# A change to a kernel

A Trainium2 kernel in Tile. Each change is traced through the code before it is run; then its result is given, and at the end why.

## The inputs

From the reference program:

~~~python
D_MODEL = 1024
BATCH = 1
SEQ = 256
DEPTH = 2
D_MIX = D_MODEL
CONV_CH = D_MIX // 2
SGU_CH = D_MIX - CONV_CH
CONV_GROUPS = 8
SGU_HEADS = 4
SGU_HEAD_DIM = SGU_CH // SGU_HEADS
CONV_WIDTH = 31
CHUNK = 128
D_IN = 2 * CONV_CH + 2 * SGU_CH
D_FF = 2816
N_EXPERTS = 8
TOP_K = 2
N_DENSE = (DEPTH + 1) // 2
N_MOE = DEPTH // 2
EPS = 1e-6
kernel_name = "hybrid_conv_gmlp_moe_block"
_drawn_inputs = setup_inputs
def setup_inputs(seed: int = 0) -> dict:
    key = jax.random.key(seed)
    ks = jax.random.split(key, 24)
    nrm = lambda k, shp, s: jax.random.normal(k, shp, jnp.float32) * s
    L = DEPTH
    return {
        "x": nrm(ks[0], (BATCH, SEQ, D_MODEL), 1.0),
        "norm_mix": 1.0 + nrm(ks[1], (L, D_MODEL), 0.05),
        "w_in": nrm(ks[2], (L, D_MODEL, D_IN), D_MODEL ** -0.5),
        "conv_w": nrm(ks[3], (L, CONV_WIDTH, 1, CONV_CH), CONV_WIDTH ** -0.5),
        "conv_b": nrm(ks[4], (L, CONV_CH), 0.02),
        "conv_ng": 1.0 + nrm(ks[5], (L, CONV_CH), 0.05),
        "conv_nb": nrm(ks[6], (L, CONV_CH), 0.02),
        "sgu_ng": 1.0 + nrm(ks[7], (L, SGU_CH), 0.05),
        "sgu_nb": nrm(ks[8], (L, SGU_CH), 0.02),
        "sgu_w": nrm(ks[9], (L, SGU_HEADS, CHUNK, CHUNK), CHUNK ** -0.5),
        "sgu_b": 1.0 + nrm(ks[10], (L, SGU_HEADS, CHUNK), 0.1),
        "w_out": nrm(ks[11], (L, D_MIX, D_MODEL), D_MIX ** -0.5),
        "norm_ffn": 1.0 + nrm(ks[12], (L, D_MODEL), 0.05),
        "ffn_wg": nrm(ks[13], (N_DENSE, D_MODEL, D_FF), D_MODEL ** -0.5),
        "ffn_wu": nrm(ks[14], (N_DENSE, D_MODEL, D_FF), D_MODEL ** -0.5),
        "ffn_wd": nrm(ks[15], (N_DENSE, D_FF, D_MODEL), D_FF ** -0.5),
        "moe_router": nrm(ks[16], (N_MOE, D_MODEL, N_EXPERTS), D_MODEL ** -0.5),
        "moe_wg": nrm(ks[17], (N_MOE, N_EXPERTS, D_MODEL, D_FF), D_MODEL ** -0.5),
        "moe_wu": nrm(ks[18], (N_MOE, N_EXPERTS, D_MODEL, D_FF), D_MODEL ** -0.5),
        "moe_wd": nrm(ks[19], (N_MOE, N_EXPERTS, D_FF, D_MODEL), D_FF ** -0.5),
        "norm_final": 1.0 + nrm(ks[20], (D_MODEL,), 0.05),
    }
def setup_inputs(seed=0):
    import zlib
    import numpy as np
    out = dict(_drawn_inputs(seed))
    spreads = {}
    factors = {'conv_nb': 3.632, 'sgu_nb': 3.929}
    for name, (base, spread) in spreads.items():
        noise = np.random.default_rng([zlib.crc32(name.encode()), seed]).standard_normal(out[name].shape)
        drawn = base * np.exp(spread * noise) if base else spread * noise
        out[name] = __import__('jax').numpy.asarray(drawn.astype(out[name].dtype))
    for name, factor in factors.items():
        out[name] = (out[name] * factor).astype(out[name].dtype)
    return out
~~~

## The kernel

This version passes the check below. Parts that the changes do not touch are left out, as marked.

~~~python
from contextlib import ExitStack
import concourse.bass as bass
import concourse.tile as tile
from concourse import mybir
from concourse._compat import with_exitstack
F32 = mybir.dt.float32
F32R = mybir.dt.float32r
I32 = mybir.dt.int32
AF = mybir.ActivationFunctionType
OP = mybir.AluOpType
AX = mybir.AxisListType
PSUM = bass.MemoryType.PSUM
P = 128
S = 256
NT = 2
D = 1024
KD = D // P
# ... lines 18 to 22 left out
KF = FF // P
E = 8
EPS = 1e-6
CHUNKS = [(0, 512), (512, 512), (1024, 512), (1536, 512), (2048, 512), (2560, 256)]
# ... lines 27 to 39 left out
):
    nc = tc.nc
    V = nc.vector
    A = nc.scalar
    G = nc.gpsimd
    T = nc.tensor
    consts = ctx.enter_context(tc.tile_pool(name="consts", bufs=1))
    rawp = ctx.enter_context(tc.tile_pool(name="raw", bufs=RAW_BUFS))
    splitp = ctx.enter_context(tc.tile_pool(name="split", bufs=SPLIT_BUFS))
    mmp = ctx.enter_context(tc.tile_pool(name="mm", bufs=6, space=PSUM))
    trp = ctx.enter_context(tc.tile_pool(name="tr", bufs=2, space=PSUM))
    xs = consts.tile([P, NT, D], F32, name="xs")
    xv = x[0].rearrange("(t p) d -> p t d", p=P)
    for t in range(NT):
        nc.sync.dma_start(xs[:, t], xv[:, t])
    def mm_tile(name):
        return mmp.tile([P, 512], F32, name=name, tag="mm")
    def tr_tile(name="ptr"):
        return trp.tile([P, 512], F32, name=name, tag="tr")
    units = []
    def col_units(w, c0, n, native=()):
        wv = w.rearrange("(k p) f -> p k f", p=P)
        per = 2048 // n
        ids = []
        for k0 in range(0, KD, per):
            for h in ((2,) if k0 // per in native else (0, 1)):
                ids.append(len(units))
                units.append((wv[:, k0:k0 + per, c0:c0 + n], h, n))
        return ids
    def row_units(w, k0, k1, native=False):
        wv = w.rearrange("(k p) f -> p k f", p=P)
        ids = []
        for k in range(k0, k1, 2):
            for h in ((2,) if native else (0, 1)):
                ids.append(len(units))
                units.append((wv[:, k:k + 2, :], h, D))
        return ids
    plan = {}
    for l in range(2):
        for hf in range(2):
            plan[l, "gate", hf] = col_units(w_in[l], 512 + hf * 256, 256, NATIVE[f"gate{hf}"])
            plan[l, "a", hf] = col_units(w_in[l], hf * 256, 256, NATIVE[f"a{hf}"])
        for nm, c0 in (("v", 1536), ("u", 1024)):
            plan[l, nm] = col_units(w_in[l], c0, 512, NATIVE[nm])
        plan[l, "og"] = row_units(w_out[l], 4, 8, True)
        plan[l, "oc"] = row_units(w_out[l], 0, 4, True)
        if l == 0:
            for ci, (c0, n) in enumerate(CHUNKS):
                plan["fg", ci] = col_units(ffn_wg[0], c0, n)
                plan["fu", ci] = col_units(ffn_wu[0], c0, n)
            plan["fd"] = row_units(ffn_wd[0], 0, KF)
    for e in range(E):
        for ci, (c0, n) in enumerate(CHUNKS):
            plan["mg", e, ci] = col_units(moe_wg[0, e], c0, n)
            plan["mu", e, ci] = col_units(moe_wu[0, e], c0, n)
        plan["md", e] = row_units(moe_wd[0, e], 0, KF)
    st = dict(next=0, raw=None)
    ready = {}
    def unit_next():
        i = st["next"]
        st["next"] += 1
        ap, h, n = units[i]
        if h != 1:
            st["raw"] = rawp.tile([P, 2048], F32, name="wraw")
            nc.sync.dma_start(st["raw"].rearrange("p (k f) -> p k f", f=n), ap)
        if h == 2:
            ready[i] = (st["raw"], None)
            return
        src = st["raw"][:, h * 1024:(h + 1) * 1024]
        hi = splitp.tile([P, 1024], F32R, name="whi")
        lo = splitp.tile([P, 1024], F32R, name="wlo")
        A.activation(hi, src, AF.Copy)
        V.tensor_sub(lo, src, hi.bitcast(F32))
        ready[i] = (hi, lo)
    def unit(i):
        while st["next"] <= min(i + AHEAD, len(units) - 1):
            unit_next()
        return ready.pop(i)
    bg = []
    def pump(n):
        for _ in range(min(n, len(bg))):
            bg.pop(0)()
    def passes(bank, n, w, lo, xs_, c, t, first, last):
        sl = slice(t * P, (t + 1) * P)
        if lo is None:
            T.matmul(bank, xs_[2][:, c, sl], w, start=first, stop=last)
        else:
            T.matmul(bank, xs_[0][:, c, sl], w, start=first, stop=False)
            T.matmul(bank, xs_[0][:, c, sl], lo, start=False, stop=False)
            T.matmul(bank, xs_[1][:, c, sl], w, start=False, stop=last)
    def proj(ids, n, xs_, banks, pumps=0):
        k = 0
        for i in ids:
            hi, lo = unit(i)
            for q in range((2048 if lo is None else 1024) // n):
                for t, b in enumerate(banks):
                    ws = slice(q * n, (q + 1) * n)
                    passes(b[:, :n], n, hi[:, ws], None if lo is None else lo[:, ws], xs_, k, t, k == 0, k == KD - 1)
                k += 1
            pump(pumps)
    def down(ids, k0, as_, banks, first, last, pumps=0):
        k = k0
        for j, i in enumerate(ids):
            hi, lo = unit(i)
            nq = 2 if lo is None else 1
# ... lines 145 to 160 stand in the diff
    G.memset(ident, 0.0)
    G.affine_select(out=ident, in_=ident, compare_op=OP.not_equal, fill=1.0, base=0,
                    pattern=[[-1, P]], channel_multiplier=1)
    trim = consts.tile([P, P], F32, name="trim")
    G.memset(trim, 1.0)
    G.affine_select(out=trim, in_=trim, compare_op=OP.is_ge, fill=0.0, base=0,
                    pattern=[[1, P]], channel_multiplier=-1)
    ones = consts.tile([P, P], F32, name="ones")
    G.memset(ones, 1.0)
    blk = consts.tile([P, P], F32, name="blk")
    G.memset(blk, 0.0)
    G.memset(blk[0:64, 0:64], 1.0 / 64)
    G.memset(blk[64:128, 64:128], 1.0 / 64)
    cen = consts.tile([P, P], F32, name="cen")
    V.tensor_sub(cen, ident, blk)
    setup = tc.alloc_tile_pool(name="setup", bufs=1)
    rows = setup.tile([64, P], F32, name="rows")
    nc.scalar.dma_start(rows[0:16], norm_mix.rearrange("l (k p) -> (l k) p", p=P))
    nc.scalar.dma_start(rows[16:32], norm_ffn.rearrange("l (k p) -> (l k) p", p=P))
    nc.scalar.dma_start(rows[32:40], conv_b.rearrange("l (k p) -> (l k) p", p=P))
    nc.scalar.dma_start(rows[40:48], conv_ng.rearrange("l (k p) -> (l k) p", p=P))
    nc.scalar.dma_start(rows[48:56], conv_nb.rearrange("l (k p) -> (l k) p", p=P))
    nc.scalar.dma_start(rows[56:64], sgu_b.rearrange("l h t -> (l h) t"))
    crow = setup.tile([W * NC4, 2, P], F32, name="crow")
    nc.scalar.dma_start(crow, conv_w.rearrange("l w o (k p) -> (w o k) l p", p=P))
    vt = consts.tile([P, 64], F32, name="vt")
    cwt = consts.tile([P, 2, W * NC4], F32, name="cwt")
    ps = tr_tile()
    T.transpose(ps[:, :64], rows, ident[:64, :64])
    for l in range(2):
        T.transpose(ps[:, 64 + 128 * l:64 + 128 * l + W * NC4], crow[:, l], ident[:W * NC4, :W * NC4])
    A.activation(vt, ps[:, :64], AF.Copy)
    for l in range(2):
        A.activation(cwt[:, l], ps[:, 64 + 128 * l:64 + 128 * l + W * NC4], AF.Copy)
    setup.release()
    gfin = consts.tile([P, D], F32, name="gfin")
    nc.scalar.dma_start(gfin, bass.AP(tensor=norm_final.tensor, offset=norm_final.offset, ap=[[0, P], [1, D]]))
    smallp = ctx.enter_context(tc.tile_pool(name="small", bufs=2))
    def rsqrt(o, v, n):
        t = smallp.tile([P, 16], I32, name="rs_t")
        y = smallp.tile([P, 16], F32, name="rs_y")
        z = smallp.tile([P, 16], F32, name="rs_z")
        t, y, z = t[:, :n], y[:, :n], z[:, :n]
        V.tensor_scalar(t, v.bitcast(I32), 1, None, op0=OP.logical_shift_right)
        V.tensor_scalar(y.bitcast(I32), t, -1.0, float(0x5F3759DF), op0=OP.mult, op1=OP.add)
        for i in range(3):
            V.tensor_tensor(z, y, y, op=OP.mult)
            V.scalar_tensor_tensor(z, z, -0.5, v, op0=OP.mult, op1=OP.mult)
            V.scalar_tensor_tensor(o if i == 2 else y, z, 1.5, y, op0=OP.add, op1=OP.mult)
    def rms(pool):
        sq = pool.tile([P, D], F32, name="sq_scr", tag="scr")
        ms = smallp.tile([P, NT], F32, name="ms")
        va = smallp.tile([P, NT], F32, name="rms_v")
        r = smallp.tile([P, NT], F32, name="rstd")
        for t in range(NT):
            A.activation(sq, xs[:, t], AF.Square, accum_out=ms[:, t:t + 1])
        V.tensor_scalar(va, ms, 1.0 / D, EPS, op0=OP.mult, op1=OP.add)
        rsqrt(r, va, NT)
        return r
    def transpose_pair(src, k2):
        ps = tr_tile()
        for q in range(2):
            for t in range(NT):
                T.transpose(ps[:, q * S + t * P:q * S + (t + 1) * P], src[:, t, (2 * k2 + q) * P:(2 * k2 + q + 1) * P], ident)
        return ps
    def x_transposed(pool, g0, full):
        xh = pool.tile([P, KD, S], F32R, name="xh")
        xl = pool.tile([P, KD, S], F32R, name="xl")
        xf = pool.tile([P, KD, S], F32, name="xf") if full else None
        for k2 in range(KD // 2):
            ps = transpose_pair(xs, k2)
            for q in range(2):
                k = k2 * 2 + q
                g = vt[:, g0 + k:g0 + k + 1]
                src = ps[:, q * S:(q + 1) * S]
                A.activation(xh[:, k], src, AF.Copy, scale=g)
                V.scalar_tensor_tensor(xl[:, k], src, g, xh[:, k].bitcast(F32), op0=OP.mult, op1=OP.subtract)
                if full:
                    A.activation(xf[:, k], src, AF.Copy, scale=g)
        return xh, xl, xf
    def split_ps(h, l, ps):
        A.activation(h, ps, AF.Copy)
        V.tensor_sub(l, ps, h.bitcast(F32))
    def mixer(l):
        with ExitStack() as c2:
            pool = c2.enter_context(tc.tile_pool(name=f"mix{l}", bufs=1))
            xt = x_transposed(pool, 8 * l, True)
            r = rms(pool)
# ... lines 249 to 252 left out
            for i, g in enumerate((sgu_ng, sgu_nb)):
                nc.scalar.dma_start(sgb[:, i], bass.AP(tensor=g.tensor, offset=g.offset + l * C, ap=[[0, P], [1, C]]))
            cpad = pool.tile([P, NC4, PAD + S], F32, name="cpad")
            G.memset(cpad[:, :, :PAD], 0.0)
# ... lines 257 to 260 left out
            acc = pool.tile([P, NC4, S], F32, name="acc")
            xc = pool.tile([P, NC4, S], F32, name="xc")
            sqc = pool.tile([P, NC4, S], F32, name="sqc", tag="scr")
            y = pool.tile([P, KD, S], F32, name="y")
            def taps(cc, w):
                on_act = w > 0 and w <= ACT_TAPS
                def f():
                    col = w * NC4 + cc
                    if on_act:
                        pr = pool.tile([P, 2, S], F32, name="pr", bufs=2)
                        for q in range(2):
                            A.activation(pr[:, q], cpad[:, cc + q, w:w + S], AF.Copy, scale=cwt[:, l, col + q:col + q + 1])
                        V.tensor_tensor(acc[:, cc:cc + 2], acc[:, cc:cc + 2], pr, op=OP.add)
                        return
                    for q in range(2):
                        c = cc + q
                        wv = cwt[:, l, col + q:col + q + 1]
                        src = cpad[:, c, w:w + S]
                        if w == 0:
                            V.tensor_scalar(acc[:, c], src, wv, vt[:, 32 + 4 * l + c:33 + 4 * l + c], op0=OP.mult, op1=OP.add)
                        else:
                            V.scalar_tensor_tensor(acc[:, c], src, wv, acc[:, c], op0=OP.mult, op1=OP.add)
                return f
            def conv_norm(c0, m):
                def f():
                    n = 4 * m
                    for c in range(c0, c0 + m):
                        ps = tr_tile("pcen")
                        T.matmul(ps[:, :S], cen, acc[:, c], start=True, stop=True)
                        A.activation(sqc[:, c], ps[:, :S], AF.Square)
                        A.activation(xc[:, c], ps[:, :S], AF.Copy)
                    ps = tr_tile("pvar")
                    for q in range(m):
                        for t in range(NT):
                            o = q * 4 + t * 2
                            T.matmul(ps[:, o:o + 2], sqc[:, c0 + q, t * P:(t + 1) * P], blk[:, 0:128:64], start=True, stop=True)
                    va = smallp.tile([P, 8], F32, name="cvar")
                    rs = smallp.tile([P, 8], F32, name="crs")
                    V.tensor_scalar(va[:, :n], ps[:, :n], EPS, None, op0=OP.add)
                    rsqrt(rs[:, :n], va[:, :n], n)
                    rb = smallp.tile([P, 8, 64], F32, name="crb", bufs=1)
                    A.activation(rb[:, :n], rs[:, :n, None].to_broadcast([P, n, 64]), AF.Copy)
                    ps = tr_tile("prb")
                    for q in range(m):
                        for t in range(NT):
                            o = q * 4 + t * 2
                            T.transpose(ps[:, q * S + t * P:q * S + (t + 1) * P], rb[:, o:o + 2], ident)
                    V.tensor_tensor(xc[:, c0:c0 + m], xc[:, c0:c0 + m], ps[:, :m * S].rearrange("p (c s) -> p c s", c=m), op=OP.mult)
                    for c in range(c0, c0 + m):
                        i = 4 * l + c
                        A.activation(y[:, c], xc[:, c], AF.Silu, scale=vt[:, 40 + i:41 + i], bias=vt[:, 48 + i:49 + i])
                return f
            for hf in range(2):
                cs = slice(hf * 256, (hf + 1) * 256)
                bk = [mm_tile("zg") for _ in range(NT)]
                proj(plan[l, "gate", hf], 256, xt, bk, pumps=PUMPS["g1"])
                for t in range(NT):
                    A.activation(sig[:, t, cs], bk[t][:, :256], AF.Sigmoid, scale=r[:, t:t + 1])
                bk = [mm_tile("za") for _ in range(NT)]
                proj(plan[l, "a", hf], 256, xt, bk, pumps=PUMPS["a1"])
                for t in range(NT):
                    V.scalar_tensor_tensor(cg[:, t, cs], bk[t][:, :256], r[:, t:t + 1], sig[:, t, cs], op0=OP.mult, op1=OP.mult)
                ps = transpose_pair(cg, hf)
                A.activation(cpad[:, 2 * hf:2 * hf + 2, PAD:], ps.rearrange("p (c s) -> p c s", c=2), AF.Copy)
                bg.extend(taps(2 * hf, w) for w in range(W))
                bg.append(conv_norm(2 * hf, 2))
            bk = [mm_tile("zv") for _ in range(NT)]
            proj(plan[l, "v"], 512, xt, bk, pumps=PUMPS["v"])
            for t in range(NT):
                A.activation(v[:, t], bk[t], AF.Gelu, scale=r[:, t:t + 1])
            ps = tr_tile()
            for h in range(4):
                T.transpose(ps[:, h * P:(h + 1) * P], swr[:, h], ident)
            V.tensor_tensor(wst, ps.rearrange("p (h t) -> p h t", h=4),
                            trim[:, None, :].to_broadcast([P, 4, P]), op=OP.mult)
            st6 = smallp.tile([P, 8, 6], F32, name="st6")
            mv = smallp.tile([P, 8, 2], F32, name="mv")
            for i in range(8):
                t, h = divmod(i, 4)
                V.bn_stats(st6[:, i], v[:, t, h * P:(h + 1) * P])
                V.bn_aggr(mv[:, i], st6[:, i])
            va = smallp.tile([P, 8], F32, name="vva")
            rv = smallp.tile([P, 8], F32, name="rv")
            nb = smallp.tile([P, 8], F32, name="nb")
            V.tensor_scalar(va, mv[:, :, 1], EPS, None, op0=OP.add)
            rsqrt(rv, va, 8)
            V.scalar_tensor_tensor(nb, mv[:, :, 0], -1.0, rv, op0=OP.mult, op1=OP.mult)
            for i in range(8):
                t, h = divmod(i, 4)
                A.activation(v[:, t, h * P:(h + 1) * P], v[:, t, h * P:(h + 1) * P], AF.Identity,
                             scale=rv[:, i:i + 1], bias=nb[:, i:i + 1])
            for i in range(2):
                V.tensor_tensor(v, v, sgb[:, i, None, :].to_broadcast([P, NT, C]), op=(OP.mult, OP.add)[i])
            bk = [mm_tile("zu") for _ in range(NT)]
            proj(plan[l, "u"], 512, xt, bk, pumps=PUMPS["u"])
            for t in range(NT):
                A.activation(u[:, t], bk[t], AF.Gelu, scale=r[:, t:t + 1])
            for t in range(NT):
                sp = mm_tile("sp")
                for h in range(4):
                    T.matmul(sp[:, h * P:(h + 1) * P], wst[:, h], v[:, t, h * P:(h + 1) * P], start=True, stop=True)
                for h in range(4):
                    sl = slice(h * P, (h + 1) * P)
                    V.scalar_tensor_tensor(u[:, t, sl], sp[:, sl], vt[:, 56 + 4 * l + h:57 + 4 * l + h], u[:, t, sl],
                                           op0=OP.add, op1=OP.mult)
            for c2_ in range(2):
                ps = transpose_pair(u, c2_)
                A.activation(y[:, 4 + c2_ * 2:6 + c2_ * 2], ps.rearrange("p (c s) -> p c s", c=2), AF.Copy)
            bk = [[mm_tile("wo") for _ in range(2)] for _ in range(NT)]
            down(plan[l, "og"], 4, (None, None, y), bk, True, False, pumps=PUMPS["og"])
            pump(len(bg))
            down(plan[l, "oc"], 0, (None, None, y), bk, False, True)
            for h in range(2):
                for t in range(NT):
# ... lines 375 to 381 stand in the diff
        else:
            A.activation(sg[:, :n], pg[:, :n], AF.Silu, scale=g_scale)
            V.scalar_tensor_tensor(sg[:, :n], pu[:, :n], g_scale, sg[:, :n], op0=OP.mult, op1=OP.mult)
        return sg
    def dense():
        with ExitStack() as c2:
            pool = c2.enter_context(tc.tile_pool(name="ffn", bufs=1))
            xt = x_transposed(pool, 16, False)
            r = rms(pool)
            ah = pool.tile([P, KF, S], F32R, name="ah")
            al = pool.tile([P, KF, S], F32R, name="al")
            def transposes(ci, sgs):
                c0, n = CHUNKS[ci]
                for j2 in range(n // 256):
                    ps = tr_tile()
                    for q in range(2):
                        for t in range(NT):
                            o = j2 * 256 + q * P
                            T.transpose(ps[:, q * S + t * P:q * S + (t + 1) * P], sgs[t][:, o:o + P], ident)
                    k = c0 // P + j2 * 2
                    split_ps(ah[:, k:k + 2], al[:, k:k + 2], ps.rearrange("p (c s) -> p c s", c=2))
            pend = None
            for ci, (c0, n) in enumerate(CHUNKS):
                pg = [mm_tile("pg") for _ in range(NT)]
                proj(plan["fg", ci], n, xt, pg)
                if pend is not None:
                    transposes(*pend)
                pu = [mm_tile("pu") for _ in range(NT)]
                proj(plan["fu", ci], n, xt, pu)
                pend = (ci, [act_unit(pool, n, pg[t], pu[t], r[:, t:t + 1], "sg") for t in range(NT)])
            bk = [[mm_tile("pd") for _ in range(2)] for _ in range(NT)]
            ids = plan["fd"]
            down(ids[:4], 0, (ah, al), bk, True, False)
            transposes(*pend)
            down(ids[4:], 4, (ah, al), bk, False, True)
            for h in range(2):
                for t in range(NT):
                    sl = slice(h * 512, (h + 1) * 512)
                    V.tensor_tensor(xs[:, t, sl], xs[:, t, sl], bk[t][h], op=OP.add)
    def moe():
        with ExitStack() as c2:
# ... lines 423 to 429 stand in the diff
            cint = pool.tile([P, 1], I32, name="cint")
            pool = tc.alloc_tile_pool(name="route", bufs=1)
            gffn = pool.tile([P, D], F32, name="gffn")
# ... lines 433 to 439 stand in the diff
                            pattern=[[1, E], [-1, E]], channel_multiplier=0)
            trs = pool.tile([P, P], F32, name="trs")
# ... lines 442 to 495 stand in the diff
            V.tensor_reduce(l12[:, 0], sc, axis=AX.X, op=OP.add)
            V.tensor_tensor(sc, lg, top2, op=OP.mult)
# ... lines 498 to 503 stand in the diff
            V.tensor_scalar(g12[:, 1], dl, -0.5, 0.5, op0=OP.mult, op1=OP.add)
            for t in range(NT):
                V.tensor_scalar(gate[:, t], top1[:, t], g12[:, 0, t:t + 1], None, op0=OP.mult)
                V.scalar_tensor_tensor(gate[:, t], top2[:, t], g12[:, 1, t:t + 1], gate[:, t], op0=OP.mult, op1=OP.add)
            pc = tr_tile("pcnt")
            for t in range(NT):
                T.matmul(pc[:, 0:E], ones, sel[:, t], start=(t == 0), stop=(t == NT - 1))
            cmax = pool.tile([P, 1], F32, name="cmax")
            V.tensor_reduce(cmax, pc[:, :E], axis=AX.X, op=OP.max)
# ... lines 513 to 536 stand in the diff
            al = pool.tile([P, KF, P], F32R, name="mal")
            def transposes(ci, sg):
                c0, n = CHUNKS[ci]
                m = n // P
                ps = tr_tile()
                for q in range(m):
# ... lines 543 to 590 stand in the diff
                ready.clear()
                st.update(next=0)
                ex = []
                for e in range(E):
# ... lines 595 to 626 stand in the diff
def kernel(**inputs):
    import numpy as _np
    import concourse.bacc as _bacc
    from concourse.bass_utils import run_bass_kernel_spmd as _run
    nc = _bacc.Bacc("TRN2", target_bir_lowering=False, num_devices=1)
    arrays, args = {}, []
    for name in _INS:
        a = _np.ascontiguousarray(inputs[name])
        arrays[f"in_{name}_dram"] = a
        args.append(nc.dram_tensor(f"in_{name}_dram", a.shape, mybir.dt.from_np(a.dtype), kind="ExternalInput").ap())
    for i, (shape, dtype) in enumerate(_OUTS):
        args.append(nc.dram_tensor(f"out_{i}_dram", shape, mybir.dt.from_np(_np.dtype(dtype)), kind="ExternalOutput").ap())
    with tile.TileContext(nc) as tc:
        hybrid_trunk(tc, *args)
    r = _run(nc, [arrays], core_ids=[0])
    return r.results[0]["out_0_dram"]
~~~

## The check

Each version is built for the chip and then run in the instruction-level simulator with its race detector on. The run must end, and the outputs must be finite and agree with the reference within bounds. A version can fail by a data race, a semaphore race, a deadlock, NaN or inf, wrong values, a read of memory that it has not written, or a refusal by the build. The simulator fills memory that was never written with NaN and refuses most reads of bytes that still belong to an earlier tile. Tile gives a tile its slot at its first write; tiles of one tag take their slots in the order in which the code first writes them, while other ready work may be reordered; a deadlock over slots is found when the kernel is built. The race detector takes semaphore waits and drains, with what follows from them, as order. Queue order serves between TensorE's matmuls and transposes, except in the row-tile case below; on another engine it does not order a compute instruction's write after an earlier compute instruction's read, whatever the distance. It also counts as data races, when nothing orders them, two engines on one PSUM bank and 32-partition quadrant, reads included; two matmuls from different row tiles of one tiling mode into one bank and quadrant; and two Pool instructions in which different Q7 cores both read or both write the same 16 partitions, the cores being counted from each operand's start partition. A wait on an engine's compute instruction covers its earlier compute instructions. Most reads of SBUF or PSUM bytes last written under another tensor's name are refused, padding included.

## Change 1, to the kernel above

~~~diff
--- before.py
+++ after.py
@@ -145,16 +145,17 @@
             for q in range(nq):
                 f = first and j == 0 and q == 0
                 z = last and j == len(ids) - 1 and q == nq - 1
-                for t in range(len(banks)):
-                    sl = slice(t * P, (t + 1) * P)
-                    if lo is None:
-                        seq = ((hi, as_[2][:, k, sl]),)
-                    else:
-                        seq = ((hi, as_[0][:, k, sl]), (lo, as_[0][:, k, sl]), (hi, as_[1][:, k, sl]))
-                    for pi, (w, s) in enumerate(seq):
-                        for h in range(2):
-                            o = q * D + h * 512
-                            T.matmul(banks[t][h], s, w[:, o:o + 512], start=(f and pi == 0), stop=(z and pi == len(seq) - 1))
+                for hs in (((0,), (1,)) if z else ((0, 1),)):
+                    for t in range(len(banks)):
+                        sl = slice(t * P, (t + 1) * P)
+                        if lo is None:
+                            seq = ((hi, as_[2][:, k, sl]),)
+                        else:
+                            seq = ((hi, as_[0][:, k, sl]), (lo, as_[0][:, k, sl]), (hi, as_[1][:, k, sl]))
+                        for pi, (w, s) in enumerate(seq):
+                            for h in hs:
+                                o = q * D + h * 512
+                                T.matmul(banks[t][h], s, w[:, o:o + 512], start=(f and pi == 0), stop=(z and pi == len(seq) - 1))
                 k += 1
             pump(pumps)
     ident = consts.tile([P, P], F32, name="ident")
@@ -375,7 +376,7 @@
                     sl = slice(h * 512, (h + 1) * 512)
                     V.tensor_tensor(xs[:, t, sl], xs[:, t, sl], bk[t][h], op=OP.add)
     def act_unit(pool, n, pg, pu, g_scale, name):
-        sg = pool.tile([P, 512], F32, name=name, bufs=4)
+        sg = pool.tile([P, 512], F32, name=name, tag="msg", bufs=4)
         if g_scale is None:
             A.activation(sg[:, :n], pg[:, :n], AF.Silu)
             V.tensor_tensor(sg[:, :n], sg[:, :n], pu[:, :n], op=OP.mult)
@@ -423,7 +424,7 @@
             pool = c2.enter_context(tc.tile_pool(name="moe", bufs=1))
             hh = pool.tile([P, NT, D], F32R, name="hh")
             hl = pool.tile([P, NT, D], F32R, name="hl")
-            oh = pool.tile([P, E, NT, P], F32R, name="oh")
+            oh = pool.tile([P, NT, E, P], F32R, name="oh")
             pos = pool.tile([P, NT, E], F32, name="pos")
             gate = pool.tile([P, NT, E], F32, name="gate")
             iot = pool.tile([P, P], F32, name="iot")
@@ -433,7 +434,7 @@
             nc.scalar.dma_start(gffn, bass.AP(tensor=norm_ffn.tensor, offset=norm_ffn.offset + D, ap=[[0, P], [1, D]]))
             rw = pool.tile([P, KD, E], F32, name="rw")
             nc.scalar.dma_start(rw, moe_router[0].rearrange("(k p) e -> p k e", p=P))
-            G.iota(iot, pattern=[[1, P]], base=0, channel_multiplier=0, allow_small_or_imprecise_dtypes=True)
+            G.iota(iot, pattern=[[1, P]], base=-1024, channel_multiplier=0, allow_small_or_imprecise_dtypes=True)
             tri8 = pool.tile([P, E, E], F32, name="tri8")
             G.memset(tri8, 1.0)
             G.affine_select(out=tri8, in_=tri8, compare_op=OP.is_gt, fill=0.0, base=0,
@@ -442,54 +443,60 @@
             G.memset(trs, 1.0)
             G.affine_select(out=trs, in_=trs, compare_op=OP.is_gt, fill=0.0, base=0,
                             pattern=[[1, P]], channel_multiplier=-1)
-            r = rms(pool)
-            h = pool.tile([P, NT, D], F32, name="h")
-            for t in range(NT):
-                V.scalar_tensor_tensor(h[:, t], xs[:, t], r[:, t:t + 1], gffn, op0=OP.mult, op1=OP.mult)
-                A.activation(hh[:, t], h[:, t], AF.Copy)
             ht = pool.tile([P, KD, S], F32, name="ht")
             for k2 in range(KD // 2):
-                ps = tr_tile()
+                ps = transpose_pair(xs, k2)
                 for q in range(2):
                     k = k2 * 2 + q
-                    for t in range(NT):
-                        T.transpose(ps[:, q * S + t * P:q * S + (t + 1) * P], h[:, t, k * P:(k + 1) * P], ident)
-                A.activation(ht[:, k2 * 2:k2 * 2 + 2], ps.rearrange("p (c s) -> p c s", c=2), AF.Copy)
+                    g = vt[:, 24 + k:25 + k]
+                    if k2 < 2:
+                        A.activation(ht[:, k], ps[:, q * S:(q + 1) * S], AF.Copy, scale=g)
+                    else:
+                        V.tensor_scalar(ht[:, k], ps[:, q * S:(q + 1) * S], g, None, op0=OP.mult)
             pl = tr_tile("plog")
             for t in range(NT):
                 for k in range(KD):
                     T.matmul(pl[:, t * E:(t + 1) * E], ht[:, k, t * P:(t + 1) * P], rw[:, k], start=(k == 0), stop=(k == KD - 1))
             lg = pool.tile([P, NT, E], F32, name="lg")
             V.tensor_copy(lg, pl[:, :NT * E].rearrange("p (t e) -> p t e", t=NT))
-            for t in range(NT):
-                V.tensor_sub(hl[:, t], h[:, t], hh[:, t].bitcast(F32))
+            xg_ = pool.tile([P, NT, D], F32, name="xg_")
+            r = rms(pool)
             gt = pool.tile([P, NT, E, E], F32, name="gt")
             eq = pool.tile([P, NT, E, E], F32, name="eq")
             rank = pool.tile([P, NT, E], F32, name="rank")
-            for t in range(NT):
-                other = lg[:, t, None, :].to_broadcast([P, E, E])
-                mine = lg[:, t, :, None].to_broadcast([P, E, E])
-                V.tensor_tensor(gt[:, t], other, mine, op=OP.is_gt)
-                V.tensor_tensor(eq[:, t], other, mine, op=OP.is_equal)
-                V.tensor_tensor(eq[:, t], eq[:, t], tri8, op=OP.mult)
+            other = lg[:, :, None, :].to_broadcast([P, NT, E, E])
+            mine = lg[:, :, :, None].to_broadcast([P, NT, E, E])
+            V.tensor_tensor(gt, other, mine, op=OP.is_gt)
+            V.tensor_tensor(eq, other, mine, op=OP.is_equal)
+            V.tensor_tensor(eq, eq, tri8[:, None].to_broadcast([P, NT, E, E]), op=OP.mult)
             V.tensor_tensor(gt, gt, eq, op=OP.add)
             V.tensor_reduce(rank, gt, axis=AX.X, op=OP.add)
             top1 = pool.tile([P, NT, E], F32, name="top1")
             top2 = pool.tile([P, NT, E], F32, name="top2")
             sel = pool.tile([P, NT, E], F32, name="sel")
             V.tensor_scalar(sel, rank, 2.0, None, op0=OP.is_lt)
-            V.tensor_scalar(top1, rank, 1.0, None, op0=OP.is_lt)
-            V.tensor_sub(top2, sel, top1)
             pp = tr_tile("ppos")
             T.matmul(pp[:, 0:E], trs, sel[:, 0], start=True, stop=True)
             T.matmul(pp[:, E:2 * E], ones, sel[:, 0], start=True, stop=False)
             T.matmul(pp[:, E:2 * E], trs, sel[:, 1], start=False, stop=True)
-            V.tensor_scalar(pos, sel, -1024.0, 1024.0, op0=OP.mult, op1=OP.add)
-            V.tensor_tensor(pos, pos, pp[:, :2 * E].rearrange("p (t e) -> p t e", t=NT), op=OP.add)
-            def one_hot(e, dst):
-                for t in range(NT):
-                    V.tensor_scalar(dst[:, t], iot, pos[:, t, e:e + 1], None, op0=OP.is_equal)
-            one_hot(0, oh[:, 0])
+            V.scalar_tensor_tensor(pos, sel, -1024.0, pp[:, :2 * E].rearrange("p (t e) -> p t e", t=NT), op0=OP.mult, op1=OP.add)
+            def one_hot(e0):
+                for t in range(NT):
+                    V.tensor_tensor(oh[:, t, e0:e0 + 2], iot[:, None, :].to_broadcast([P, 2, P]),
+                                    pos[:, t, e0:e0 + 2, None].to_broadcast([P, 2, P]), op=OP.is_equal)
+            one_hot(0)
+            for hf in range(2):
+                cs = slice(hf * 512, (hf + 1) * 512)
+                for t in range(NT):
+                    V.tensor_tensor(xg_[:, t, cs], xs[:, t, cs], gffn[:, cs], op=OP.mult)
+            for hf in range(2):
+                cs = slice(hf * 512, (hf + 1) * 512)
+                for t in range(NT):
+                    A.activation(hh[:, t, cs], xg_[:, t, cs], AF.Copy, scale=r[:, t:t + 1])
+                    V.scalar_tensor_tensor(hl[:, t, cs], xg_[:, t, cs], r[:, t:t + 1], hh[:, t, cs].bitcast(F32),
+                                           op0=OP.mult, op1=OP.subtract)
+            V.tensor_scalar(top1, rank, 1.0, None, op0=OP.is_lt)
+            V.tensor_sub(top2, sel, top1)
             sc = pool.tile([P, NT, E], F32, name="sc")
             l12 = pool.tile([P, 2, NT], F32, name="l12")
             V.tensor_tensor(sc, lg, top1, op=OP.mult)
@@ -498,6 +505,7 @@
             V.tensor_reduce(l12[:, 1], sc, axis=AX.X, op=OP.add)
             dl = pool.tile([P, NT], F32, name="dl")
             V.tensor_sub(dl, l12[:, 0], l12[:, 1])
+            V.tensor_tensor(dl, dl, r, op=OP.mult)
             A.activation(dl, dl, AF.Tanh, scale=0.5)
             g12 = pool.tile([P, 2, NT], F32, name="g12")
             V.tensor_scalar(g12[:, 0], dl, 0.5, 0.5, op0=OP.mult, op1=OP.add)
@@ -513,24 +521,25 @@
             V.tensor_copy(cint, cmax)
             pool.release()
             pool = c2.enter_context(tc.tile_pool(name="experts", bufs=1))
-            def gather(ohe):
-                xh = pool.tile([P, KD, P], F32R, name="xgh", bufs=2)
-                xl = pool.tile([P, KD, P], F32R, name="xgl", bufs=2)
-                for src, dst in ((hh, xh), (hl, xl)):
-                    for k4 in range(2):
+            def gather(e0):
+                xh = pool.tile([P, KD, 2 * P], F32R, name="xgh")
+                xl = pool.tile([P, KD, 2 * P], F32R, name="xgl")
+                for k2 in range(KD // 2):
+                    for src, dst in ((hh, xh), (hl, xl)):
                         ps = tr_tile("pgat")
-                        for q in range(4):
-                            k = k4 * 4 + q
+                        for q in range(2):
+                            k = k2 * 2 + q
                             for t in range(NT):
-                                T.matmul(ps[:, q * P:(q + 1) * P], src[:, t, k * P:(k + 1) * P], ohe[:, t],
+                                T.matmul(ps[:, q * 256:(q + 1) * 256], src[:, t, k * P:(k + 1) * P],
+                                         oh[:, t, e0:e0 + 2].rearrange("p e s -> p (e s)"),
                                          start=(t == 0), stop=(t == NT - 1))
-                        A.activation(dst[:, k4 * 4:k4 * 4 + 4], ps.rearrange("p (k s) -> p k s", k=4), AF.Copy)
+                        A.activation(dst[:, k2 * 2:k2 * 2 + 2], ps.rearrange("p (k s) -> p k s", k=2), AF.Copy)
                 return xh, xl
-            def back(ohe):
+            def back(e):
                 pt = pool.tile([P, NT, P], F32R, name="pt", bufs=2)
                 ps = tr_tile("ppt")
                 for t in range(NT):
-                    T.transpose(ps[:, t * P:(t + 1) * P], ohe[:, t].bitcast(F32), ident)
+                    T.transpose(ps[:, t * P:(t + 1) * P], oh[:, t, e].bitcast(F32), ident)
                 A.activation(pt, ps[:, :S].rearrange("p (t s) -> p t s", t=NT), AF.Copy)
                 return pt
             ah = pool.tile([P, KF, P], F32R, name="mah")
@@ -543,48 +552,20 @@
                     T.transpose(ps[:, q * P:(q + 1) * P], sg[:, q * P:(q + 1) * P], ident)
                 k = c0 // P
                 split_ps(ah[:, k:k + m], al[:, k:k + m], ps[:, :n].rearrange("p (c s) -> p c s", c=m))
-            def combine(e, pd, pt):
+            def combine(e, pd, pt, after=None):
                 oh_ = pool.tile([P, 2, 512], F32R, name="eoh")
                 ol_ = pool.tile([P, 2, 512], F32R, name="eol")
                 for h2 in range(2):
                     split_ps(oh_[:, h2], ol_[:, h2], pd[h2])
-                for h2 in range(2):
-                    for t in range(NT):
+                for t in range(NT):
+                    for h2 in range(2):
                         ps = tr_tile("pcomb")
                         T.matmul(ps, pt[:, t], oh_[:, h2], start=True, stop=False)
                         T.matmul(ps, pt[:, t], ol_[:, h2], start=False, stop=True)
                         sl = slice(h2 * 512, (h2 + 1) * 512)
                         V.scalar_tensor_tensor(xs[:, t, sl], ps, gate[:, t, e:e + 1], xs[:, t, sl], op0=OP.mult, op1=OP.add)
-            xg = gather(oh[:, 0])
-            prev = None
-            for e in range(E):
-                xh, xl = xg
-                pend = None
-                for ci, (c0, n) in enumerate(CHUNKS):
-                    pg = mm_tile("mpg")
-                    proj(plan["mg", e, ci], n, (xh, xl), [pg])
-                    if pend is not None:
-                        transposes(*pend)
-                    if ci == 0:
-                        pt = back(oh[:, e])
-                        if prev is not None:
-                            combine(*prev)
-                            prev = None
-                    pu = mm_tile("mpu")
-                    proj(plan["mu", e, ci], n, (xh, xl), [pu])
-                    pend = (ci, act_unit(pool, n, pg, pu, None, "msg"))
-                    if ci == 2 and e + 1 < E:
-                        one_hot(e + 1, oh[:, e + 1])
-                pd = [mm_tile("mpd") for _ in range(2)]
-                ids = plan["md", e]
-                down(ids[:4], 0, (ah, al), [pd], True, False)
-                transposes(*pend)
-                down(ids[4:16], 4, (ah, al), [pd], False, False)
-                if e + 1 < E:
-                    xg = gather(oh[:, e + 1])
-                down(ids[16:], 16, (ah, al), [pd], False, True)
-                prev = (e, pd, pt)
-            combine(*prev)
+                    if after is not None:
+                        after(t)
             def second_half():
                 V.tensor_scalar(pos, pos, -128.0, None, op0=OP.add)
                 units.clear()
@@ -595,32 +576,77 @@
                     g = [(col_units(moe_wg[0, e], c0, n), col_units(moe_wu[0, e], c0, n)) for c0, n in CHUNKS]
                     ex.append((g, row_units(moe_wd[0, e], 0, KF)))
                 for e in range(E):
-                    one_hot(e, oh[:, e])
-                    xh, xl = gather(oh[:, e])
-                    pt = back(oh[:, e])
+                    if e % 2 == 0:
+                        one_hot(e)
+                        xg2 = gather(e)
+                    pt = back(e)
                     for ci, (c0, n) in enumerate(CHUNKS):
                         pg = mm_tile("mpg")
-                        proj(ex[e][0][ci][0], n, (xh, xl), [pg])
+                        proj(ex[e][0][ci][0], n, slots(xg2, e), [pg])
                         pu = mm_tile("mpu")
-                        proj(ex[e][0][ci][1], n, (xh, xl), [pu])
+                        proj(ex[e][0][ci][1], n, slots(xg2, e), [pu])
                         transposes(ci, act_unit(pool, n, pg, pu, None, "msg"))
                     pd = [mm_tile("mpd") for _ in range(2)]
                     down(ex[e][1], 0, (ah, al), [pd], True, True)
                     combine(e, pd, pt)
+            def slots(xg, e):
+                o = (e % 2) * P
+                return tuple(v[:, :, o:o + P] for v in xg)
+            xg = gather(0)
+            prev = None
+            for e in range(E):
+                xt = slots(xg, e)
+                pend = None
+                for ci, (c0, n) in enumerate(CHUNKS):
+                    pg = mm_tile("mpg")
+                    proj(plan["mg", e, ci], n, xt, [pg])
+                    if pend is not None:
+                        transposes(*pend)
+                    if ci == 0:
+                        pt = back(e)
+                        if prev is not None:
+                            combine(*prev)
+                            prev = None
+                    pu = mm_tile("mpu")
+                    proj(plan["mu", e, ci], n, xt, [pu])
+                    pend = (ci, act_unit(pool, n, pg, pu, None, "msg"))
+                    if ci == 2 and e % 2 and e + 1 < E:
+                        one_hot(e + 1)
+                pd = [mm_tile("mpd") for _ in range(2)]
+                ids = plan["md", e]
+                down(ids[:4], 0, (ah, al), [pd], True, False)
+                transposes(*pend)
+                down(ids[4:16], 4, (ah, al), [pd], False, False)
+                if e % 2 and e + 1 < E:
+                    xg = gather(e + 1)
+                down(ids[16:], 16, (ah, al), [pd], False, True)
+                prev = (e, pd, pt)
+            combine(*prev)
             cnt = nc.values_load(cint[0:1, 0:1], min_val=0, max_val=S)
             with tc.If(cnt > P):
                 second_half()
+            ov = out[0].rearrange("(t p) d -> p t d", p=P)
+            def finish(t):
+                ms = smallp.tile([P, 2], F32, name="fms")
+                va = smallp.tile([P, 2], F32, name="fva")
+                rf = smallp.tile([P, 1], F32, name="frs")
+                for h2 in range(2):
+                    sl = slice(h2 * 512, (h2 + 1) * 512)
+                    sq = pool.tile([P, 512], F32, name="fsq", tag="msg", bufs=4)
+                    A.activation(sq, xs[:, t, sl], AF.Square, accum_out=ms[:, h2:h2 + 1])
+                V.tensor_scalar(va[:, 0:1], ms[:, 0:1], 1.0 / D, EPS, op0=OP.mult, op1=OP.add)
+                V.scalar_tensor_tensor(va[:, 1:2], ms[:, 1:2], 1.0 / D, va[:, 0:1], op0=OP.mult, op1=OP.add)
+                rsqrt(rf, va[:, 1:2], 1)
+                for h2 in range(2):
+                    sl = slice(h2 * 512, (h2 + 1) * 512)
+                    V.scalar_tensor_tensor(xs[:, t, sl], xs[:, t, sl], rf, gfin[:, sl], op0=OP.mult, op1=OP.mult)
+                    nc.sync.dma_start(ov[:, t, sl], xs[:, t, sl])
+            for t in range(NT):
+                finish(t)
     mixer(0)
     dense()
     mixer(1)
     moe()
-    with tc.tile_pool(name="fin", bufs=1) as pool:
-        r = rms(pool)
-        y = pool.tile([P, NT, D], F32, name="y")
-        ov = out[0].rearrange("(t p) d -> p t d", p=P)
-        for t in range(NT):
-            V.scalar_tensor_tensor(y[:, t], xs[:, t], r[:, t:t + 1], gfin, op0=OP.mult, op1=OP.mult)
-            nc.sync.dma_start(ov[:, t], y[:, t])
 _INS = ["x", "norm_mix", "w_in", "conv_w", "conv_b", "conv_ng", "conv_nb", "sgu_ng", "sgu_nb", "sgu_w", "sgu_b",
         "w_out", "norm_ffn", "ffn_wg", "ffn_wu", "ffn_wd", "moe_router", "moe_wg", "moe_wu", "moe_wd", "norm_final"]
 _OUTS = [((1, S, D), "float32")]
~~~

### Trace

1. Hunks in diff order.
 - `down`: on the last k (`z`), `hs` runs (0,) then (1,).
 - `act_unit`: tag `msg` instead of the default.
 - `oh`: [P,E,NT,P] becomes [P,NT,E,P].
 - `iot`: base -1024.
 - Router: `ht` now comes from `xs` with `vt` scaling, split over ACT and VectorE; `h` is gone, `xg_` is new, and `r` comes later.
 - `gt`/`eq`: one instruction for both t. `pos`: one op from PSUM. `one_hot(e0)`: two experts at once. `hh`/`hl`: by halves. `dl` is multiplied by `r`.
 - `gather(e0)`: pairs, `xgh`/`xgl` [P,KD,256] with one slot. `back(e)` indexes `oh`. `combine`: t outer, unused `after`.
 - The expert loop moves below `second_half`, with `slots`.
 - `finish(t)` replaces the `fin` pool, using `fms`, `fva`, `frs` and `fsq` (tag `msg`) and normalizing `xs` in place.

2. `down`. Could a start flag clear a partial sum? `start=(f and pi == 0)`. For `fd`, 22 k's: k=0 has f true, z false, so `hs=((0,1),)` as before. At k=21, f is false and every start is False. Each (t,h) still gets its three passes once, the last with stop true. For native `oc`, two units with nq=2: z occurs only at j=1, q=1, and `first` is False there. In `second_half`, both first and last are True over 11 pair-ids × 2 halves, so f and z fall on different k. Each (t,h) is its own mm bank. The sums are unchanged.

3. `msg` in `dense`: two tiles per chunk, with `pend` holding two; four slots serve both generations. `transposes(*pend)` precedes the next `act_unit` in code, so slots free in order.

4. One-hot arithmetic. Selected: `pos` = -1024 + rank, from `sel, -1024.0, pp`. `iot` runs -1024..-897, so rank 0 hits column 0 and rank 127 hits column 127. Unselected: `pos` is a prefix count, 0..255, never negative, hence no match. After `V.tensor_scalar(pos, pos, -128.0, ...)`, selected rank 128 gives -1024, rank 0 gives -1152 (no match), and unselected values lie in -128..127. Both halves are right, and all the numbers are exact in fp32. The one PSUM input of that instruction is `pp`; `sel` is in SBUF, so the PSUM rule of one PSUM tensor input per VectorE instruction is kept.

5. Router columns. `norm_ffn` sits in rows 16:32, layer 1 at 24..31; `vt[:, 24 + k:25 + k]` is that gain for channel block k. Each `ps` bank is read by one engine only: ACT for k2 0 and 1, VectorE for 2 and 3. `xs` was written by mixer(1). All eight `ht[:, k]` are written before the `plog` matmuls.

6. Does dropping `r` from the logits alter routing? `lg` is now the old logit divided by a positive per-token `r`. Both sides of a comparison belong to one token on one partition, so ranks agree apart from rounding on near ties. The gate needs the true difference: `V.tensor_tensor(dl, dl, r, op=OP.mult)` stands before the Tanh, both operands [P,NT]. Column t of `r` is token block t. The gate comes out as before.

7. Are the wider comparisons legal? `other` is [P,2,8,8] with free steps 8,0,1; `mine` has 8,1,0; `tri8[:, None]` has 0,8,1. Three free dims each. The Trainium skill, on the DVE's scalar operands, names the tensor-tensor layout as three 3-D patterns, and on SBUF it takes the partition from dim 0 with an element step for each later dim. Three free dims fit. All operands start at partition 0. The reduce over the last axis is unchanged.

8. `one_hot(0)`: out `oh[:, t, 0:2]` is [P,2,128]; in0 broadcasts `iot`, in1 broadcasts `pos`; F32R output by a VectorE op. Expert e0+i lands in oh[:,t,e0+i]. `back(e)` transposes `oh[:, t, e]`, [P,128], into columns t*128, the same data as earlier.

9. `hh`/`hl`. `xg_` halves are all written before their readers; `r` is produced by `rms(pool)` ahead of them. `hh` is x·g·r rounded, and `hl` is x·g·r minus that. `sq_scr` comes from the route pool as it did before. `xg_` 8 KiB replaces `h` 8 KiB; xgh 8 KiB × 1 replaces 4 KiB × 2; `oh` is the same size. The new small tiles are tens of bytes. Space does not move materially.

10. `gather`. For k2=0: q=0 writes columns 0:256 with t=0 start and t=1 stop; then q=1 start clears the bank's bits. The Trainium skill (PSUM) warns that a second start in a bank breaks a group still open; q=0's group is already closed, and its data stay. The moving operand is a contiguous [P,256], under 512. Copies go to dst[:, 2k2:2k2+2] as (k, s=256), 512 columns. k2=3 fills k=6,7. Column e·128+s matches `slots`: o = (e%2)*128.

11. Single slot of `xgh`. Trips: e=0 uses offset 0 of gather(0); e=1 uses offset 128; at e=1, ci=2, `one_hot(2)` runs, and after `down(ids[4:16])` `gather(2)` runs. All proj readers of e=1 precede it in code, so the new tile's first write waits on readers that do not depend on it. e=2 does no gather; e=3 gathers 4, e=5 gathers 6, e=7 is stopped by `e + 1 < E`. No cycle, and every `oh` pair is written before it is gathered. `pt` still has at most two live, since `combine(*prev)` follows `back(e)`.

12. `proj` with `slots`: banks is one, so t=0 and sl=0:128 of the sliced view. Expert units have h 0 and 1, so `lo` is never None and a two-tuple suffices. `second_half` is called after `slots` is bound; its even trips gather and its odd trips reuse `xg2`. The two-slot `pt` still fits there.

13. `combine` t outer: the four (t,h2) updates touch disjoint parts of `xs`; `after` is None in both calls.

14. `finish`. ACT writes `ms` columns 0 and 1; VectorE reads column 0, then column 1 with va column 0: mean square = (m0+m1)/D + EPS. `rsqrt(rf, va[:, 1:2], 1)` writes all of [P,1] at i=2. Then xs = xs·rf·gfin in place, equal addresses on both sides, after the Square reads that feed rf. DMA follows to `ov[:, t, sl]`. The four stores cover `out` once. `gfin` was loaded in setup.

15. Does `fsq` after the If meet live bytes? `pool` is then experts; tag `msg` with four [P,512] slots. Old occupants were read by transposes in the loop or in the If body. `xs` is also written inside the If and read after it, so the join has to be ordered anyway; Tile tracks both through the same access history, and its notes treat the If as one unit. How a slot last held inside an untaken branch is released is not printed; nothing shown makes it fail. `fsq` itself is never read.

16. Is `r` overwritten early? `rstd` has two slots, and nothing allocates that tag after moe's `rms`. The removed fin block leaves no orphaned name.

17. Weighing: indices, flags, order and sizes all close. The riskiest new access is `fsq` and `xs` in `finish` after the If, closed by the tag's four slots and the tracked `xs` writes; next is the single-slot `xgh`, closed by `if e % 2 and e + 1 < E: xg = gather(e + 1)` standing after the last reader. The forecast is a pass.

Verdict before the run: it passes the check (chance of passing: 88 in 100).

### Result

The version passed the check.

## Why change 1 passed

A near version deadlocked:

~~~text
DeadlockException: Deadlock detected!
Tile pt_10254 (needed by I-10200, BassTileConditionalBlock from kernel.py::625) is waiting for a slot of tag 'pt' (without tag= or offset=, a tile's tag is its name) of pool 'experts' (bufs=2); only 1 of that tag's slots is held (by pt_9398), but this control-flow block can't start until as many are free as its body uses.
If the tiles on a line above must be live at the same time, raise bufs= for their tag or give some of them another tag.
  line 663, in kernel: with tile.TileContext(nc) as tc:
~~~

From that version to this one:

~~~diff
--- before.py
+++ after.py
@@ -622,4 +622,5 @@
                 down(ids[16:], 16, (ah, al), [pd], False, True)
                 prev = (e, pd, pt)
+            combine(*prev)
             cnt = nc.values_load(cint[0:1, 0:1], min_val=0, max_val=S)
             with tc.If(cnt > P):
@@ -641,5 +642,6 @@
                     V.scalar_tensor_tensor(xs[:, t, sl], xs[:, t, sl], rf, gfin[:, sl], op0=OP.mult, op1=OP.mult)
                     nc.sync.dma_start(ov[:, t, sl], xs[:, t, sl])
-            combine(*prev, after=finish)
+            for t in range(NT):
+                finish(t)
     mixer(0)
     dense()
~~~

The place most exposed is the conditional. `second_half` calls `back(e)` for eight experts, and each call makes a `pt` tile with `bufs=2`, so the body uses both slots. The main loop ends with `prev = (e, pd, pt)`, which leaves expert 7's `pt` still to be read.

In this version `combine(*prev)` stands before `with tc.If(cnt > P):`. Its matmuls are the last readers of that tile, so it can be released and both slots can be free before the block starts.

In the near version the reader was `combine(*prev, after=finish)`, placed after the block. The message says `pt_10254` waits, that one slot is held by `pt_9398`, and that the block "can't start until as many are free as its body uses". `pt_9398` is likely expert 7's tile, since it is the only `pt` still unread there. The block waits for a slot whose reader is ordered after the block.

The deciding rule comes from the message. With `combine` moved up, `finish(t)` runs alone after the block, so its in-place scaling of `xs` also follows every update. The build found the deadlock, so the near version gave no program for a chip.

The trace in hindsight. The forecast was right, but the trace reached it without naming the line that decides it. Steps 11 and 12 count `pt` slots inside the loop and inside the block ("The two-slot `pt` still fits there"). That is true, but neither asks whether expert 7's `pt` is held across the block.

Step 13 is false: "`after` is None in both calls". `combine` has three call sites: in `second_half`, in the loop and after the loop. `after` is None in all three. The count misses one call, and the trace does not mention the one before the If.

Step 15 asked the right kind of question about slots and the If, but for `fsq`, and left it on unprinted behaviour. The pass settles that doubt for the build and the simulator.

To carry over. When a change moves work across a `tc.If`, list the tiles whose last reader comes after the block, and check that each tag the body uses still has as many free slots as the body needs before it starts.
